# Two-layer RMSNorm, gated FFN and windowed attention, gMLP and pooling mixer

A Trainium2 kernel in raw Bass for eight cores, and a series of changes to it. Each change is traced through the code, then its result is given.

Each core keeps 18 blocks of 128 tokens in `X` and applies norms, feed-forward parts and mixers to halves of at most nine blocks, in tiles of at most three. The code does not issue instructions directly: `P.add` records tasks for TensorE, ScalarE, VectorE, Pool and the sync queue, and a scheduler later orders and emits them. A task names what it reads and writes as `Res` objects or as `Handle` slots of small pools, and `add` turns these names into `deps` edges to earlier tasks. The eight PSUM banks are two exclusive pools, `pF` and `pG`, and weights are streamed into the four slots of `FW` and the two of `MW`. Each compute engine has one semaphore, and DMA loads and stores have their own.

## The inputs

The reference program's inputs, by name, type and shape, before any split over the cores:

~~~text
x: float32 [2, 8192, 1024]
ffn1_norm: float32 [2, 1024]
ffn1_w_gate: float32 [2, 1024, 2816]
ffn1_w_up: float32 [2, 1024, 2816]
ffn1_w_down: float32 [2, 2816, 1024]
mix_norm: float32 [2, 1024]
w_in: float32 [2, 1024, 1536]
attn_sinks: float32 [2, 8]
gmlp_v_norm: float32 [2, 256]
gmlp_w_s: float32 [2, 4, 128, 128]
gmlp_b: float32 [2, 4, 128]
pool_w: float32 [2, 4, 64, 64]
pool_scale: float32 [2, 256]
w_out: float32 [2, 1024, 1024]
ffn2_norm: float32 [2, 1024]
ffn2_w_gate: float32 [2, 1024, 2816]
ffn2_w_up: float32 [2, 1024, 2816]
ffn2_w_down: float32 [2, 2816, 1024]
final_norm: float32 [1024]
~~~

## The kernel

This version passes the check below. Parts that the changes do not touch are left out, as marked.

~~~python
import contextlib
import numpy as np
import concourse.bass as bass
import concourse.mybir as mybir
from concourse.bass_utils import run_bass_kernel_spmd
F32 = mybir.dt.float32
BF16 = mybir.dt.bfloat16
AF = mybir.ActivationFunctionType
ALU = mybir.AluOpType
AX = mybir.AxisListType
ENGS = ("pe", "act", "dve", "pool", "sp")
D = 1024
DFF = 2816
NFC = DFF // 128
DEPTH = 2
SEQ = 8192
BATCH = 2
NCORES = 8
OWN = 2048
HALO = 256
T = OWN + HALO
NB = T // 128
OWNB = HALO // 128
SPLIT = 9
HT = 9 * 128
MXB = 3
MXT = MXB * 128
EPS = 1e-6
QUARTERS = [6, 6, 5, 5]
NCV = 78
HEAD_PERM = [0, 4, 1, 5, 2, 6, 3, 7]
MASKV = -1.0e30
NFRONT = 6
FILLS = 2
SKEW = 2
NWS = 4
NMS = 2
TABLE = {"silu": 18, "tanh": 0, "exp": 0, "gelu": 11, "sqrt": 3}
HAS_TANH = (0, 11, 18)
class Res:
    __slots__ = ("writer", "readers")
    def __init__(self):
        self.writer = None
        self.readers = []
class Handle:
    __slots__ = ("pool", "i", "res", "users", "left", "order")
    def __init__(self, pool):
        self.pool = pool
        self.i = None
        self.res = Res()
        self.users = []
        self.left = 0
class BufPool:
    def __init__(self, n, exclusive=False):
        self.n = n
        self.exclusive = exclusive
        self.cur = [None] * n
        self.sems = None
        self.queue = []
        self.turn = 0
    def new(self):
        return Handle(self)
class Task:
    __slots__ = ("id", "eng", "instrs", "deps", "dur", "cls", "sem", "opens", "handles", "func",
                 "start", "fin", "idx", "val", "nleft", "outs", "nbytes", "lag", "xpose")
class Prog:
    def __init__(self, nc):
        self.nc = nc
        self.tasks = []
        self.n_dma_sem = 0
        self.cls = 1
    def new_dma_sem(self):
        self.n_dma_sem += 1
        return self.n_dma_sem - 1
    def add(self, eng, instrs, dur, rd=(), wr=(), func=None, sem=None, nbytes=0, cls=None, lag=0.0, xpose=False, after=()):
        t = Task()
        t.id = len(self.tasks)
        t.eng, t.instrs, t.dur, t.func, t.sem, t.nbytes = eng, list(instrs), dur, func, sem, nbytes
        t.cls = self.cls if cls is None else cls
        t.lag = lag
        t.xpose = xpose
        t.opens, t.handles = [], []
        deps = set()
        def plain(x, write):
            if isinstance(x, Handle):
                if not x.users:
                    t.opens.append(x)
                    x.order = len(x.pool.queue)
                    x.pool.queue.append(x)
                if t not in x.users:
                    x.users.append(t)
                    t.handles.append(x)
                write = write or x.pool.exclusive
                x = x.res
            if write:
                if x.writer is not None:
                    deps.add(x.writer)
                deps.update(x.readers)
                x.writer = t
                x.readers = []
            else:
                if x.writer is not None:
                    deps.add(x.writer)
                x.readers.append(t)
        for x in rd:
            plain(x, False)
        for x in wr:
            plain(x, True)
        deps.update(after)
        deps.discard(t)
        t.deps = deps
        t.outs = []
        t.start = t.fin = None
        self.tasks.append(t)
        return t
# ... lines 116 to 235 left out
    def emit(self, finals):
# ... lines 237 to 265 left out
        with contextlib.ExitStack() as st:
            esem = {e: st.enter_context(nc.semaphore("s_" + e)) for e in ENGS if e != "sp"}
            dsem = [st.enter_context(nc.semaphore("d%d" % i)) for i in range(self.n_dma_sem)]
# ... lines 269 to 284 left out
            def _(e):
                run("pe", e)
            @block.scalar
            def _(e):
                run("act", e)
            @block.vector
            def _(e):
                run("dve", e)
            @block.gpsimd
            def _(e):
                run("pool", e)
            @block.sync
            def _(e):
                run("sp", e)
                for t in finals:
                    e.wait_ge(dsem[t.sem], t.val)
def split_tiles(b0, b1, mx=MXB):
    n = b1 - b0
    k = -(-n // mx)
    base, rem = divmod(n, k)
    out = []
    b = b0
    for i in range(k):
        s = base + (1 if i < rem else 0)
        out.append((b, b + s))
        b += s
    return out
def t_mm(*ns):
    return sum(max(n / 2400.0 + 0.0025, 0.056) for n in ns)
def t_act(n, ap=0):
    return 0.19 + 0.093 * ap + n / 1200.0
def t_dve(n):
    return 0.15 + n / 960.0
def t_pool(n):
    return 0.19 + n * 0.0017
def build_program():
    nc = bass.Bass("TRN2", target_bir_lowering=False)
    def din(name, shape):
        return nc.dram_tensor(name, list(shape), F32, kind="ExternalInput").ap()
# ... lines 324 to 335 left out
    out_d = nc.dram_tensor("out", [128, OWN // 128, 8, 128], F32, kind="ExternalOutput").ap()
    with contextlib.ExitStack() as st:
        def sb(name, shape, dt):
            return st.enter_context(nc.sbuf_tensor("s_" + name, list(shape), dt))
        X = sb("X", [128, NB, 8, 128], F32)
        H = sb("H", [128, 8, T], BF16)
        aT = sb("aT", [128, max(QUARTERS), HT], BF16)
        FW = sb("FW", [128, NWS, 2048], BF16)
        MW = sb("MW", [128, NMS, 2048], BF16)
        QT = sb("QT", [128, 4, HT], BF16)
        KP = sb("KP", [128, 2, HT + 128], BF16)
        VP = sb("VP", [128, 10, 2, 128], BF16)
        GUT = sb("GUT", [128, 2, HT], BF16)
        GVN = sb("GVN", [128, 9, 256], BF16)
# ... lines 350 to 359 left out
        smb = sb("smb", [128, 4, 16], F32)
        gst = sb("gst", [128, 16], F32)
        t16 = sb("t16", [128, 16], F32)
        cvec = sb("cvec", [128, NCV], F32)
# ... lines 364 to 366 left out
        WT = sb("WT", [128, 512], BF16)
        biasB = sb("biasB", [128, 256], F32)
        BD = sb("BD", [128, 256], BF16)
        masks = sb("masks", [128, 512], BF16)
        onesm = sb("onesm", [128, 128], BF16)
        epsc = sb("epsc", [128, 2], F32)
        PS = st.enter_context(nc.psum_tensor("PS", [128, 8, 512], F32))
        P = Prog(nc)
        pF = BufPool(4, exclusive=True)
        pG = BufPool(4, exclusive=True)
        pFW = BufPool(NWS)
        pFW.sems = [P.new_dma_sem() for _ in range(NWS)]
        pMW = BufPool(NMS)
        pMW.sems = [P.new_dma_sem() for _ in range(NMS)]
        pst = BufPool(2)
        psq = BufPool(2)
        pacc = BufPool(1)
        pE = BufPool(2)
        pPm = BufPool(2)
        pPm.sems = [P.new_dma_sem() for _ in range(2)]
        pPTs = BufPool(8)
        ptg = BufPool(3)
        psm = BufPool(4)
        def fb(h):
            return PS[:, h.i, :]
        def gb(h):
            return PS[:, 4 + h.i, :]
        rX = [[Res() for _ in range(8)] for _ in range(NB)]
        rH = [[Res() for _ in range(8)] for _ in range(NB)]
        rA = {}
        rQ, rGU, rKP, rVP, rGV = {}, {}, {}, {}, {}
        rPT = [Res()] * 2
        rdT = [Res()] * 2
        rcar, rgst, rt16 = Res(), Res(), Res()
        def rs(d, *keys):
            out = []
            for k in keys:
                if k not in d:
                    d[k] = Res()
                out.append(d[k])
            return out
        rc, rcb, rks, rcv, reps, rvng, rbias, rWT, rBD, rmk = [Res() for _ in range(10)]
        def I(name, *a, **kw):
            return lambda e: getattr(e, name)(*a, **kw)
        def mm(out, lhsT, rhs, start, stop):
            return lambda e: e.matmul(out(), lhsT=lhsT(), rhs=rhs(), start=start, stop=stop)
        def xs(a0, a1, k):
            return X[:, a0:a1, k, :]
        def tv(ap):
            return ap.rearrange("p (b t) -> p b t", t=128)
        tiles0 = split_tiles(0, SPLIT) + split_tiles(SPLIT, NB)
        loads = []
        xsem = [P.new_dma_sem() for _ in tiles0]
        def load_x(i, k0, k1, after=()):
            b0, b1 = tiles0[i]
            return P.add("sp", [I("dma_start", out=X[:, b0:b1, k0:k1, :], in_=xT_d[:, b0:b1, k0:k1, :])], 0.1,
                         wr=[rX[b][k] for b in range(b0, b1) for k in range(k0, k1)],
                         sem=xsem[i] if k0 == 0 else P.new_dma_sem(), nbytes=512 * (b1 - b0) * 128 * (k1 - k0) * 0.6, after=after)
        P.add("dve", [I("memset", epsc[:, 0:1], EPS)], 0.2, wr=[reps])
        P.add("sp", [I("dma_start", out=cvec[:], in_=cvec_d)], 0.1, wr=[rcv], sem=P.new_dma_sem(), nbytes=40000)
        x0 = [load_x(0, 0, 4), load_x(0, 4, 8)]
        xa = [load_x(i, 0, 8) for i in (1, 2)]
        P.add("dve", [I("memset", onesm[:], 1.0 / D)], 0.2, wr=[rks])
        P.add("act", [lambda e: e.activation(out=epsc[:, 1:2], in_=epsc[:, 0:1], func=AF.Sqrt)], 0.25, rd=[reps], wr=[Res()], func="sqrt", cls=0)
        gate = {1: x0, 2: xa[0:1], 3: xa[1:2]}
        def rest(w3):
            P.add("sp", [
                I("dma_start", out=poolc[:], in_=poolc_d),
            ], 0.1, rd=[rcv], wr=[rc], sem=P.new_dma_sem(), nbytes=20000, after=[w3])
            for i in range(3, len(tiles0)):
                load_x(i, 0, 8, after=[w3])
        def consts_layer(l):
            after = [t for t in P.tasks if t.sem == "ring"][7:8] if l == 0 else []
            P.add("sp", [I("dma_start", out=vng[:], in_=vng_d[:, l * 256:(l + 1) * 256])], 0.1, wr=[rvng], sem=P.new_dma_sem(), nbytes=131072, after=after)
            P.add("sp", [I("dma_start", out=biasB[:], in_=biasB_d[:, l * 256:(l + 1) * 256])], 0.1, wr=[rbias], sem=P.new_dma_sem(), nbytes=131072, after=after)
            P.add("pool", [I("dma_start", out=WT[:], in_=wsT_d[:, l * 512:(l + 1) * 512])], 1.0, wr=[rWT], sem=P.new_dma_sem(), nbytes=131072, after=after)
            P.add("pool", [I("dma_start", out=BD[:], in_=poolbd_d[:, l * 256:(l + 1) * 256])], 1.0, wr=[rBD], sem=P.new_dma_sem(), nbytes=65536, after=after)
            P.add("pool", [lambda e: e.affine_select(out=WT[:].rearrange("p (a i) -> p a i", i=128), in_=WT[:].rearrange("p (a i) -> p a i", i=128),
                                                     pattern=[[0, 4], [1, 128]], compare_op=ALU.is_ge, fill=0.0, base=0, channel_multiplier=-1)],
                  2.0, wr=[rWT])
            if l == 0:
                P.add("pool", [I("dma_start", out=masks[:], in_=masks_d)], 1.0, wr=[rmk], sem=P.new_dma_sem(), nbytes=131072, after=after)
                P.add("dve", [I("tensor_scalar", out=nsink[:], in0=cvec[:, 62:78], scalar1=-1.0, scalar2=None, op0=ALU.mult)],
                      0.2, rd=[rcv], wr=[rcb])
                P.add("dve", [I("memset", KP[64:128, 0, :], 0.0), I("memset", KP[0:64, 1, :], 0.0),
                              I("memset", VP[:, :, 0, 64:128], 0.0), I("memset", VP[:, :, 1, 0:64], 0.0)], 3.0, wr=[rcb])
        def cv(col, n=1):
            return cvec[:, col:col + n]
        def norm_tile(b0, b1, gcol, dst, dres, cls=0, direct=False):
            t0, t1 = b0 * 128, b1 * 128
            NT = t1 - t0
            def square(i):
                q = psq.new()
                P.add("act", [lambda e, : e.activation(out=sqb[:, q.i, :, 0:NT].rearrange("p k (b t) -> p b k t", t=128),
                                                                in_=X[:, b0:b1, 2 * i:2 * i + 2, :], func=AF.Square)],
                      t_act(2 * NT), rd=[rX[b][k] for b in range(b0, b1) for k in (2 * i, 2 * i + 1)], wr=[q], cls=cls)
                return q
            def lane(ap):
                return ap[:, :, 0:NT]
            if direct:
                h = pG.new()
                for i in range(4):
                    q = square(i)
                    P.add("pe", [mm(lambda: gb(h)[:, 0:NT], lambda: onesm[:], lambda q=q, j=j: sqb[:, q.i, j, 0:NT],
                                    i == 0 and j == 0, i == 3 and j == 1) for j in range(2)],
                          t_mm(NT, NT), rd=[q, rks], wr=[h], cls=cls)
            else:
                ac = pacc.new()
                q0 = square(0)
                q1 = square(1)
                P.add("pool", [lambda e: e.tensor_tensor(out=lane(accb), in0=lane(sqb[:, q0.i, :, :]), in1=lane(sqb[:, q1.i, :, :]), op=ALU.add)],
                      t_pool(2 * NT), rd=[q0, q1], wr=[ac], cls=cls)
                for i in (2, 3):
                    q = square(i)
                    P.add("pool", [lambda e, q=q: e.tensor_tensor(out=lane(accb), in0=lane(accb), in1=lane(sqb[:, q.i, :, :]), op=ALU.add)],
                          t_pool(2 * NT), rd=[q], wr=[ac], cls=cls)
                r = psq.new()
                P.add("pool", [lambda e: e.tensor_tensor(out=sqb[:, r.i, 0, 0:NT], in0=accb[:, 0, 0:NT], in1=accb[:, 1, 0:NT], op=ALU.add)],
                      t_pool(NT), rd=[ac], wr=[r], cls=cls)
                h = pG.new()
                P.add("pe", [mm(lambda: gb(h)[:, 0:NT], lambda: onesm[:], lambda: sqb[:, r.i, 0, 0:NT], True, True)],
                      t_mm(NT), rd=[r, rks], wr=[h], cls=cls)
            P.add("act", [lambda e: e.activation(out=gb(h)[:, 0:NT], in_=gb(h)[:, 0:NT], func=AF.Sqrt, bias=epsc[:, 0:1], scale=1.0)],
                  t_act(NT, 1), rd=[reps], wr=[h], func="sqrt", cls=cls)
            P.add("dve", [lambda e: e.reciprocal(out=gb(h)[:, 0:NT], in_=gb(h)[:, 0:NT])], 0.15 + NT / 160.0, wr=[h], cls=cls)
            for k in range(8):
                P.add("dve", [lambda e, k=k: e.scalar_tensor_tensor(out=dst(k), in0=xs(b0, b1, k), scalar=cv(gcol + k),
                                                                     in1=tv(gb(h)[:, 0:NT]), op0=ALU.mult, op1=ALU.mult)],
                      t_dve(NT), rd=[h, rcv] + [rX[b][k] for b in range(b0, b1)], wr=dres(k), cls=cls)
        def norm_half(b0, b1, gcol, direct=False):
            for (a0, a1) in split_tiles(b0, b1):
                norm_tile(a0, a1, gcol, lambda k, a0=a0, a1=a1: tv(H[:, k, a0 * 128:a1 * 128]),
                          lambda k, a0=a0, a1=a1: [rH[b][k] for b in range(a0, a1)], direct=direct)
        def ffn(fid, hb0, b0, b1, mode, tail=None):
            tl = split_tiles(b0, b1)
            def gate_up(w, j, a0, a1):
                t0, t1 = a0 * 128, a1 * 128
                NT = t1 - t0
                l0, l1 = t0 - hb0 * 128, t1 - hb0 * 128
                hres = [rH[b][k] for b in range(a0, a1) for k in range(8)]
                g, u = pF.new(), pF.new()
                def proj(ps, o):
                    P.add("pe", [mm(lambda: fb(ps)[:, 0:NT], lambda k=k: FW[:, w.i, o + k * 128:o + (k + 1) * 128],
                                    lambda k=k: H[:, k, t0:t1], k == 0, k == 7) for k in range(8)],
                          t_mm(*[NT] * 8), rd=[w] + hres, wr=[ps])
                proj(g, 0)
                proj(u, 1024)
                s = pst.new()
                ra = rs(rA, *[(j, b - hb0) for b in range(a0, a1)])
                if mode == "silu":
                    P.add("act", [lambda e: e.activation(out=stm[:, s.i, 0:NT], in_=fb(g)[:, 0:NT], func=AF.Silu)],
                          t_act(NT), rd=[g], wr=[s], func="silu")
                else:
                    P.add("act", [lambda e: e.activation(out=stm[:, s.i, 0:NT], in_=fb(g)[:, 0:NT], func=AF.Tanh, scale=0.5)],
                          t_act(NT), rd=[g], wr=[s], func="tanh")
                    P.add("dve", [lambda e: e.scalar_tensor_tensor(
                        out=stm[:, s.i, 0:NT], in0=stm[:, s.i, 0:NT], scalar=1.0, in1=fb(g)[:, 0:NT],
                        op0=ALU.add, op1=ALU.mult)], t_dve(NT), rd=[g], wr=[s])
                P.add("dve", [lambda e: e.tensor_tensor(
                    out=aT[:, j, l0:l1], in0=stm[:, s.i, 0:NT], in1=fb(u)[:, 0:NT], op=ALU.mult)],
                    t_dve(NT), rd=[s, u], wr=ra)
            def down(w, d, G, a0, a1):
                t0, t1 = a0 * 128, a1 * 128
                NT = t1 - t0
                l0, l1 = t0 - hb0 * 128, t1 - hb0 * 128
                o = pF.new()
                w0 = (d % 2) * G * 128
                P.add("pe", [mm(lambda: fb(o)[:, 0:NT], lambda j=j: FW[:, w.i, w0 + j * 128:w0 + (j + 1) * 128],
                                lambda j=j: aT[:, j, l0:l1], j == 0, j == G - 1) for j in range(G)],
                      t_mm(*[NT] * G), rd=[w] + rs(rA, *[(j, b - hb0) for j in range(G) for b in range(a0, a1)]), wr=[o])
                P.add("dve", [lambda e: e.scalar_tensor_tensor(
                    out=xs(a0, a1, d), in0=tv(fb(o)[:, 0:NT]), scalar=0.5 if mode == "silu" else 0.25,
                    in1=xs(a0, a1, d), op0=ALU.mult, op1=ALU.add)],
                    t_dve(NT), rd=[o], wr=[rX[b][d] for b in range(a0, a1)])
            def load_gu(c):
                w = pFW.new()
                first = fid == 0 and hb0 == 0
                t = P.add("pool", [lambda e: e.dma_start(out=FW[:, w.i, :], in_=wgu_d[fid, c])], 1.0,
                          wr=[w], sem="ring", nbytes=128 * 4096, lag=0.5, after=gate.get(c, ()) if first else ())
                if first and c == 3:
                    rest(t)
                return w
            def load_dn(d, c0, G):
                w = pFW.new()
                P.add("pool", [lambda e: e.dma_start(
                    out=FW[:, w.i, 0:2 * G * 128].rearrange("p (d n) -> p d n", d=2),
                    in_=wdn_d[fid, d:d + 2, :, c0 * 128:(c0 + G) * 128].rearrange("d p n -> p d n"))], 1.0,
                    wr=[w], sem="ring", nbytes=128 * G * 512, lag=0.5)
                return w
            c0 = 0
            for G in QUARTERS:
                for j in range(G):
                    w = load_gu(c0 + j)
                    for (a0, a1) in tl:
                        gate_up(w, j, a0, a1)
                if tail and c0 + G == NFC:
                    ws = [load_dn(d, c0, G) for d in range(0, 8, 2)]
                    for (a0, a1) in tail:
                        for d in range(8):
                            down(ws[d // 2], d, G, a0, a1)
                        final([(a0, a1)], True)
                    return
                for d in range(8):
                    if d % 2 == 0:
                        w = load_dn(d, c0, G)
                    for (a0, a1) in tl:
                        down(w, d, G, a0, a1)
                c0 += G
        def mixer(l, zb0, zb1, ob0, base, first):
            P.cls = 0
            tl = split_tiles(zb0, zb1)
            def hr(a0, a1):
                return [rH[b][k] for b in range(a0, a1) for k in range(8)]
            def yr(b, m0, m1):
                return [rH[b][k] for k in range(m0, m1)]
            def load(src):
                w = pMW.new()
                t0 = [t for t in P.tasks if t.sem == "ring"][3:4]
                P.add("pool", [lambda e: e.dma_start(out=MW[:, w.i, :], in_=src)], 1.0,
                      wr=[w], sem="ring", nbytes=128 * 4096, lag=0.3, after=t0)
                return w
            def zmm(w, o, a0, x0, a1):
                g = pG.new()
                N = a1 * 128 - x0
                P.add("pe", [mm(lambda: gb(g)[:, 0:N], lambda k=k: MW[:, w.i, o + k * 128:o + (k + 1) * 128],
                                lambda k=k: H[:, k, x0:a1 * 128], k == 0, k == 7) for k in range(8)],
                      t_mm(*[N] * 8), rd=[w] + hr(a0, a1), wr=[g])
                return g, N
            def k_tile(w, a0, a1):
                g, N = zmm(w, 0, a0, a0 * 128, a1)
                x0, x1 = (a0 - base) * 128, (a1 - base) * 128
                P.add("act", [lambda e, hh=hh: e.activation(out=KP[hh * 64:(hh + 1) * 64, hh, x0:x1],
                                                            in_=gb(g)[hh * 64:(hh + 1) * 64, 0:N], func=AF.Copy) for hh in range(2)],
                      2 * t_act(N), rd=[g, rcb], wr=rs(rKP, *range(a0 - base, a1 - base)))
            def v_block(w, b):
                g = pG.new()
                P.add("pe", [mm(lambda: gb(g)[:, 0:128], lambda k=k: H[:, k, b * 128:(b + 1) * 128],
                                lambda k=k: MW[:, w.i, 1024 + k * 128:1024 + (k + 1) * 128], k == 0, k == 7) for k in range(8)],
                      t_mm(*[128] * 8), rd=[w] + hr(b, b + 1), wr=[g])
                P.add("dve", [lambda e, hh=hh: e.tensor_copy(out=VP[:, b - base, hh, hh * 64:(hh + 1) * 64],
                                                             in_=gb(g)[:, hh * 64:(hh + 1) * 64]) for hh in range(2)],
                      2 * t_dve(64), rd=[g, rcb], wr=rs(rVP, b - base))
            def q_tile(w, o, c, a0, a1):
                g, N = zmm(w, o, a0, a0 * 128, a1)
                x0, x1 = (a0 - ob0) * 128, (a1 - ob0) * 128
                P.add("act", [lambda e: e.activation(out=QT[:, c, x0:x1], in_=gb(g)[:, 0:N], func=AF.Copy, scale=0.125)],
                      t_act(N), rd=[g, rcb], wr=rs(rQ, *[(c, b - base) for b in range(a0, a1)]))
            def u_tile(w, i, a0, a1):
                g, N = zmm(w, i * 1024, a0, a0 * 128, a1)
                x0, x1 = (a0 - ob0) * 128, (a1 - ob0) * 128
                P.add("act", [lambda e: e.activation(out=GUT[:, i, x0:x1], in_=gb(g)[:, 0:N], func=AF.Gelu_apprx_tanh)],
                      t_act(N), rd=[g], wr=rs(rGU, *[(i, b - base) for b in range(a0, a1)]), func="gelu")
            def gv_tile(w, a0, a1):
                nb = a1 - a0
                gls = [ptg.new() for _ in range(nb)]
                def one(i, b, gl):
                    g = pG.new()
                    P.add("pe", [mm(lambda: gb(g)[:, 0:256], lambda k=k: H[:, k, b * 128:(b + 1) * 128],
                                    lambda k=k: MW[:, w.i, k * 256:(k + 1) * 256], k == 0, k == 7) for k in range(8)],
                          t_mm(*[256] * 8), rd=[w] + hr(b, b + 1), wr=[g])
                    P.add("act", [lambda e: e.activation(out=tgb[:, gl.i, :], in_=gb(g)[:, 0:256], func=AF.Gelu_apprx_tanh)],
                          t_act(256), rd=[g], wr=[gl], func="gelu")
                    P.add("act", [lambda e: e.activation(out=gb(g)[:, 256:512], in_=tgb[:, gl.i, :], func=AF.Square,
                                                         accum_out=gst[:, i:i + 1])],
                          t_act(256) + 0.1, rd=[gl], wr=[rgst, g])
                def nrm(i, b, gl):
                    P.add("dve", [lambda e: e.scalar_tensor_tensor(
                        out=GVN[:, b - ob0, :], in0=tgb[:, gl.i, :], scalar=gst[:, 8 + i:9 + i], in1=vng[:],
                        op0=ALU.mult, op1=ALU.mult)], t_dve(256) * 1.2, rd=[rgst, gl, rvng], wr=rs(rGV, b - ob0))
                for i in range(nb):
                    one(i, a0 + i, gls[i])
                P.add("act", [lambda e: e.activation(out=gst[:, 4:4 + nb], in_=gst[:, 0:nb], func=AF.Sqrt, bias=epsc[:, 0:1], scale=1.0 / 256)],
                      t_act(3, 1), rd=[reps], wr=[rgst], func="sqrt")
                P.add("dve", [lambda e: e.reciprocal(out=gst[:, 8:8 + nb], in_=gst[:, 4:4 + nb])], 0.18, wr=[rgst])
                for i in range(nb):
                    nrm(i, a0 + i, gls[i])
            def pool_tile(z, c, a0, a1):
                o0 = max(a0, ob0)
                t0 = a0 * 128
                NT = (a1 - a0) * 128
                x0 = max(o0 * 128 - 32, t0)
                off = x0 - t0
                U = 16 + NT
                ulo = 16 + (o0 - a0) * 128
                no = NT - (o0 - a0) * 128
                tp = t_pool(no + 12)
                g, N = z
                if a0 > zb0 or not first:
                    P.add("pool", [lambda e: e.tensor_copy(out=PTt[:, 0, 0:16], in_=carry[:, c, :])], 0.25, rd=[rcar], wr=[rPT[c]])
                P.add("act", [lambda e: e.activation(out=PTt[:, 0, 16 + off:16 + off + N], in_=gb(g)[:, 0:N], func=AF.Copy)],
                      t_act(N), rd=[g], wr=[rPT[c]])
                P.add("pool", [lambda e: e.tensor_copy(out=carry[:, c, :], in_=PTt[:, 0, NT:NT + 16])], 0.25, rd=[rPT[c]], wr=[rcar])
                SA, SB = pE.new(), pE.new()
                def ev(h):
                    return Eb[:, h.i, :, :].rearrange("p i k -> p (i k)")
                lo = ulo - 14
                P.add("pool", [lambda e: e.tensor_tensor(out=ev(SA)[:, lo:U], in0=PTt[:, 0, lo:U], in1=PTt[:, 0, lo - 1:U - 1], op=ALU.add)],
                      tp, rd=[rPT[c]], wr=[SA, SB])
                def padd(o, i, lo, sh):
                    P.add("pool", [lambda e: e.tensor_tensor(out=ev(o)[:, lo:U], in0=ev(i)[:, lo:U], in1=ev(i)[:, lo - sh:U - sh], op=ALU.add)],
                          tp, rd=[i], wr=[o])
                padd(SB, SA, ulo - 12, 2)
                if c == 1:
                    padd(SA, SB, ulo - 8, 4)
                    padd(SB, SA, ulo, 8)
                def diff(p0, p1, S):
                    P.add("dve", [lambda e: e.scalar_tensor_tensor(
                        out=dT[p0:p1, 0, ulo - 16:NT], in0=ev(S)[p0:p1, ulo:U],
                        scalar=cvec[p0:p1, 60 + c:61 + c], in1=PTt[p0:p1, 0, ulo:U], op0=ALU.mult, op1=ALU.subtract)],
                          t_dve(no) * 1.3, rd=[S, rPT[c], rc], wr=[rdT[c]])
                    if o0 <= OWNB < a1:
                        u0 = 16 + (OWNB - a0) * 128
                        P.add("dve", [lambda e: e.tensor_tensor(
                            out=t16[p0:p1, :], in0=ev(S)[p0:p1, u0:u0 + 16],
                            in1=poolc[p0:p1, c * 16:(c + 1) * 16], op=ALU.mult)], 0.2, rd=[S, rc], wr=[rt16])
                        P.add("dve", [lambda e: e.tensor_tensor(out=dT[p0:p1, 0, u0 - 16:u0], in0=t16[p0:p1, :],
                                                                in1=PTt[p0:p1, 0, u0:u0 + 16], op=ALU.subtract)], 0.2, rd=[rt16, rPT[c]], wr=[rdT[c]])
                diff(0, 64, SA)
                diff(64, 128, SB)
                P.add("pe", [mm(lambda: gb(g)[:, 0:no], lambda: BD[:, c * 128:(c + 1) * 128],
                                lambda: dT[:, 0, ulo - 16:NT], True, True)], t_mm(no), rd=[rdT[c], rBD], wr=[g])
                P.add("act", [lambda e: e.activation(out=H[:, 6 + c, o0 * 128:a1 * 128], in_=gb(g)[:, 0:no],
                                                     func=AF.Copy, scale=cv(56 + l * 2 + c))],
                      t_act(no, 1), rd=[g, rc], wr=[r for b in range(o0, a1) for r in yr(b, 6 + c, 7 + c)])
            def unit(b, ty, gi, pt):
                mk = masks[:, 256:512] if b == OWNB else masks[:, 0:256]
                q0, q1 = (b - ob0) * 128, (b - ob0 + 1) * 128
                k0, k1 = (b - base - 1) * 128, (b - base + 1) * 128
                s, E, pm, sm = pG.new(), pE.new(), pPm.new(), psm.new()
                def S3():
                    return gb(s).rearrange("p (i k) -> p i k", i=2)
                def sv(a, n=2):
                    return smb[:, sm.i, a:a + n]
                sc = l * 8 + gi * 4 + ty * 2
                P.add("pe", [mm(lambda i=i: gb(s)[:, i * 256:(i + 1) * 256], lambda i=i: QT[:, 2 * gi + i, q0:q1],
                                lambda: KP[:, ty, k0:k1], True, True) for i in range(2)],
                      t_mm(256, 256), rd=rs(rQ, (2 * gi, b - base), (2 * gi + 1, b - base)) + rs(rKP, b - base - 1, b - base), wr=[s])
                P.add("dve", [lambda e: e.tensor_tensor(out=S3(), in0=S3(), in1=mk.unsqueeze(1).broadcast_to([128, 2, 256]), op=ALU.add)],
                      t_dve(512), rd=[rmk], wr=[s])
                P.add("dve", [lambda e: e.tensor_reduce(out=sv(0), in_=S3(), axis=AX.X, op=ALU.max, negate=True)],
                      t_dve(512), rd=[s], wr=[sm])
                P.add("dve", [lambda e: e.tensor_tensor(out=sv(2), in0=sv(0), in1=nsink[:, sc:sc + 2], op=ALU.min)],
                      0.1, rd=[rcb], wr=[sm])
                P.add("dve", [lambda e: e.tensor_tensor(out=sv(4), in0=sv(2), in1=nsink[:, sc:sc + 2], op=ALU.subtract)],
                      0.1, rd=[rcb], wr=[sm])
                P.add("act", [lambda e, i=i: e.activation(out=Eb[:, E.i, i, :], in_=gb(s)[:, i * 256:(i + 1) * 256], func=AF.Exp,
                                                          bias=sv(2 + i, 1), scale=1.0, accum_out=sv(6 + i, 1)) for i in range(2)]
                      + [lambda e: e.activation(out=sv(8), in_=sv(4), func=AF.Exp)],
                      2 * (t_act(256, 1) + 0.1) + 0.25, rd=[s], wr=[E, sm], func="exp")
                P.add("dve", [lambda e: e.tensor_tensor(out=sv(10), in0=sv(6), in1=sv(8), op=ALU.add)], 0.1, wr=[sm])
                P.add("dve", [lambda e: e.reciprocal(out=sv(12), in_=sv(10))], 0.18, wr=[sm])
                P.add("pool", [lambda e: e.tensor_tensor(out=Pm[:, pm.i, :].rearrange("p (k i j) -> p i k j", k=2, i=2),
                                                         in0=Eb[:, E.i, :, :].rearrange("p i (k j) -> p i k j", k=2),
                                                         in1=sv(12).unsqueeze(2).unsqueeze(3).broadcast_to([128, 2, 2, 128]), op=ALU.mult)],
                      t_pool(512), rd=[E, sm], wr=[pm])
                P.add("sp", [lambda e: e.dma_start_transpose(out=PTs[:, pt.i, :, :], in_=Pm[:, pm.i, :])], 1.2,
                      rd=[pm], wr=[pt], sem=pm, xpose=True)
            def pv(b, gi, pts, o):
                P.add("pe", [mm(lambda: gb(o)[:, gi * 256:(gi + 1) * 256], lambda ty=ty, kb=kb: VP[:, b - base - 1 + kb, ty, :],
                                lambda ty=ty, kb=kb: PTs[:, pts[ty].i, 2 * kb:2 * kb + 2, :].rearrange("p i q -> p (i q)"),
                                ty == 0 and kb == 0, ty == 1 and kb == 1) for ty in range(2) for kb in range(2)],
                      t_mm(*[256] * 4), rd=pts + rs(rVP, b - base - 1, b - base), wr=[o], lag=3.0)
                if gi == 1:
                    P.add("act", [lambda e: e.activation(out=H[:, 0:4, b * 128:(b + 1) * 128],
                                                         in_=gb(o).rearrange("p (c q) -> p c q", c=4), func=AF.Copy)],
                          t_act(512), rd=[o], wr=yr(b, 0, 4))
                    gmlp(b)
            def gmlp(b):
                q0, q1 = (b - ob0) * 128, (b - ob0 + 1) * 128
                g, tg = pG.new(), ptg.new()
                P.add("pe", [mm(lambda h=h: gb(g)[:, h * 128:(h + 1) * 128], lambda h=h: GVN[:, b - ob0, (h // 2) * 128:(h // 2 + 1) * 128],
                                lambda h=h: WT[:, h * 128:(h + 1) * 128], True, True) for h in range(4)],
                      t_mm(*[128] * 4), rd=rs(rGV, b - ob0) + [rWT], wr=[g])
                def bias(hh):
                    P.add("dve", [lambda e: e.tensor_tensor(
                        out=tgb[hh * 64:(hh + 1) * 64, tg.i, :].rearrange("p (c q) -> p c q", c=2),
                        in0=gb(g)[hh * 64:(hh + 1) * 64, :].rearrange("p (c h q) -> p c h q", c=2, h=2)[:, :, hh, :],
                        in1=biasB[hh * 64:(hh + 1) * 64, :].rearrange("p (c q) -> p c q", c=2), op=ALU.add)],
                          t_dve(256), rd=[g, rbias], wr=[tg])
# ... lines 746 to 750 left out
            def wout(w, d, a0, a1):
                t0, t1 = a0 * 128, a1 * 128
                NT = t1 - t0
                g = pG.new()
                w0 = (d % 2) * 1024
                P.add("pe", [mm(lambda: gb(g)[:, 0:NT], lambda m=m: MW[:, w.i, w0 + m * 128:w0 + (m + 1) * 128],
                                lambda m=m: H[:, m, t0:t1], m == 0, m == 7) for m in range(8)],
                      t_mm(*[NT] * 8), rd=[w] + hr(a0, a1), wr=[g])
                P.add("dve", [lambda e: e.tensor_tensor(out=xs(a0, a1, d), in0=tv(gb(g)[:, 0:NT]), in1=xs(a0, a1, d), op=ALU.add)],
                      t_dve(NT), rd=[g], wr=[rX[b][d] for b in range(a0, a1)])
# ... lines 761 to 823 left out
        finals = []
        def final(tl, direct=False):
            for (a0, a1) in tl:
                t0, t1 = a0 * 128, a1 * 128
                norm_tile(a0, a1, 48, lambda k, a0=a0, a1=a1: xs(a0, a1, k), lambda k, a0=a0, a1=a1: [rX[b][k] for b in range(a0, a1)], cls=0, direct=direct)
                for k in range(0, 8, 4):
                    finals.append(P.add("sp", [I("dma_start", out=out_d[:, a0 - OWNB:a1 - OWNB, k:k + 4, :], in_=X[:, a0:a1, k:k + 4, :])], 0.1,
                                        rd=[rX[b][j] for b in range(a0, a1) for j in range(k, k + 4)], sem=P.new_dma_sem(),
                                        nbytes=2048 * (t1 - t0)))
# ... lines 833 to 854 left out
    def stack(a, b):
        return np.stack([inp[a][0], inp[b][0], inp[a][1], inp[b][1]]).astype(f)
# ... lines 857 to 865 left out
    def piece(l, cols):
        n = len(cols)
        return w_in[l][:, cols].reshape(8, 128, n).transpose(1, 0, 2).reshape(128, 8 * n)
# ... lines 869 to 946 left out
_NC_CACHE = {}
# ... lines 948 to 966 left out
~~~

## The check

Each version is built for the chip and then run in the instruction-level simulator with its race detector on. The run must end, and the outputs must be finite and agree with the reference within bounds. A version can fail by a data race (a PSUM bank conflict among them), a semaphore race, a deadlock, NaN or inf, wrong values, a read of memory that it has not written, or a refusal by the build. The simulator fills memory that was never written with NaN and refuses most reads of bytes that still belong to an earlier tile.

## Change 1, to the kernel above

~~~diff
--- before.py
+++ after.py
@@ -35,7 +35,7 @@
 SKEW = 2
 NWS = 4
 NMS = 2
-TABLE = {"silu": 18, "tanh": 0, "exp": 0, "gelu": 11, "sqrt": 3}
+TABLE = {"silu": 18, "tanh": 0, "exp": 0, "gelu": 11, "ln": 6}
 HAS_TANH = (0, 11, 18)
 class Res:
     __slots__ = ("writer", "readers")
@@ -427,7 +427,7 @@
         x0 = [load_x(0, 0, 4), load_x(0, 4, 8)]
         xa = [load_x(i, 0, 8) for i in (1, 2)]
         P.add("dve", [I("memset", onesm[:], 1.0 / D)], 0.2, wr=[rks])
-        P.add("act", [lambda e: e.activation(out=epsc[:, 1:2], in_=epsc[:, 0:1], func=AF.Sqrt)], 0.25, rd=[reps], wr=[Res()], func="sqrt", cls=0)
+        P.add("act", [lambda e: e.activation(out=epsc[:, 1:2], in_=epsc[:, 0:1], func=AF.Ln)], 0.25, rd=[reps], wr=[Res()], func="ln", cls=0)
         gate = {1: x0, 2: xa[0:1], 3: xa[1:2]}
         def rest(w3):
             P.add("sp", [
@@ -486,9 +486,10 @@
                 h = pG.new()
                 P.add("pe", [mm(lambda: gb(h)[:, 0:NT], lambda: onesm[:], lambda: sqb[:, r.i, 0, 0:NT], True, True)],
                       t_mm(NT), rd=[r, rks], wr=[h], cls=cls)
-            P.add("act", [lambda e: e.activation(out=gb(h)[:, 0:NT], in_=gb(h)[:, 0:NT], func=AF.Sqrt, bias=epsc[:, 0:1], scale=1.0)],
-                  t_act(NT, 1), rd=[reps], wr=[h], func="sqrt", cls=cls)
-            P.add("dve", [lambda e: e.reciprocal(out=gb(h)[:, 0:NT], in_=gb(h)[:, 0:NT])], 0.15 + NT / 160.0, wr=[h], cls=cls)
+            P.add("act", [lambda e: e.activation(out=gb(h)[:, 0:NT], in_=gb(h)[:, 0:NT], func=AF.Ln, bias=epsc[:, 0:1], scale=1.0)],
+                  t_act(NT, 1), rd=[reps], wr=[h], func="ln", cls=cls)
+            P.add("act", [lambda e: e.activation(out=gb(h)[:, 0:NT], in_=gb(h)[:, 0:NT], func=AF.Exp, scale=-0.5)],
+                  t_act(NT), wr=[h], func="ln", cls=cls)
             for k in range(8):
                 P.add("dve", [lambda e, k=k: e.scalar_tensor_tensor(out=dst(k), in0=xs(b0, b1, k), scalar=cv(gcol + k),
                                                                      in1=tv(gb(h)[:, 0:NT]), op0=ALU.mult, op1=ALU.mult)],
@@ -635,9 +636,10 @@
                         op0=ALU.mult, op1=ALU.mult)], t_dve(256) * 1.2, rd=[rgst, gl, rvng], wr=rs(rGV, b - ob0))
                 for i in range(nb):
                     one(i, a0 + i, gls[i])
-                P.add("act", [lambda e: e.activation(out=gst[:, 4:4 + nb], in_=gst[:, 0:nb], func=AF.Sqrt, bias=epsc[:, 0:1], scale=1.0 / 256)],
-                      t_act(3, 1), rd=[reps], wr=[rgst], func="sqrt")
-                P.add("dve", [lambda e: e.reciprocal(out=gst[:, 8:8 + nb], in_=gst[:, 4:4 + nb])], 0.18, wr=[rgst])
+                P.add("act", [lambda e: e.activation(out=gst[:, 4:4 + nb], in_=gst[:, 0:nb], func=AF.Ln, bias=epsc[:, 0:1], scale=1.0 / 256)],
+                      t_act(3, 1), rd=[reps], wr=[rgst], func="ln")
+                P.add("act", [lambda e: e.activation(out=gst[:, 8:8 + nb], in_=gst[:, 4:4 + nb], func=AF.Exp, scale=-0.5)],
+                      t_act(3), wr=[rgst], func="ln")
                 for i in range(nb):
                     nrm(i, a0 + i, gls[i])
             def pool_tile(z, c, a0, a1):
~~~

The change replaces each square root and reciprocal, in `norm_tile` and `gv_tile`, by an `AF.Ln` task and an `AF.Exp` task with scale -0.5, and swaps the `sqrt` entry of `TABLE` for `ln`. Two things are to be checked: whether every `func` name still in use has its entry in `TABLE`, and whether each Exp runs after its Ln and before the readers of `gb(h)` and `gst`.

After the diff `TABLE` holds `silu`, `tanh`, `exp`, `gelu` and `ln`. The early activation into `epsc[:, 1:2]`, the `norm_tile` task and the `gv_tile` task carried `func="sqrt"`, and all three now say `func="ln"`. Both new Exp tasks say `func="ln"` too. The feed-forward part uses `silu` or `tanh`, `u_tile` and `gv_tile` use `gelu`, and `unit` uses `exp`. Each of these names finds its key, and one table set holds both ln and exp.

In `norm_tile` the last matmul task, the Ln and the Exp are three tasks with `wr=[h]`. For a write, `add` runs `deps.add(x.writer)` and then `x.writer = t`, and it drops no edge between tasks of one engine. The order is matmul, Ln, Exp, and the eight `scalar_tensor_tensor` tasks with `rd=[h, rcv]` follow the Exp. In `gv_tile`, `rgst` chains the Squares on columns 0 up, Ln on 4 up, Exp on 8 up, then `nrm`, which reads `gst[:, 8 + i:9 + i]`. With EPS added the Ln argument is positive, so exp(-0.5 ln v) is the finite reciprocal root.

Verdict: it passes the check.

Result: the version passed the check.

## Change 2, to the kernel above

~~~diff
--- before.py
+++ after.py
@@ -635,9 +635,10 @@
                         op0=ALU.mult, op1=ALU.mult)], t_dve(256) * 1.2, rd=[rgst, gl, rvng], wr=rs(rGV, b - ob0))
                 for i in range(nb):
                     one(i, a0 + i, gls[i])
-                P.add("act", [lambda e: e.activation(out=gst[:, 4:4 + nb], in_=gst[:, 0:nb], func=AF.Sqrt, bias=epsc[:, 0:1], scale=1.0 / 256)],
-                      t_act(3, 1), rd=[reps], wr=[rgst], func="sqrt")
-                P.add("dve", [lambda e: e.reciprocal(out=gst[:, 8:8 + nb], in_=gst[:, 4:4 + nb])], 0.18, wr=[rgst])
+                P.add("dve", [lambda e: e.tensor_scalar(out=gst[:, 4:4 + nb], in0=gst[:, 0:nb], scalar1=1.0 / 256, scalar2=EPS, op0=ALU.mult, op1=ALU.add)],
+                      0.18, wr=[rgst])
+                P.add("pool", [lambda e: e.tensor_tensor(out=gst[:, 8:8 + nb], in0=gst[:, 4:4 + nb], in1=epsc[:, 1:2].broadcast_to([128, nb]), op=ALU.pow)],
+                      0.3, rd=[reps], wr=[rgst])
                 for i in range(nb):
                     nrm(i, a0 + i, gls[i])
             def pool_tile(z, c, a0, a1):
~~~

The change computes the `gv_tile` reciprocal root with a `tensor_scalar` on the Vector engine and a `pow` on Pool, whose exponent operand is `epsc[:, 1:2]`. Two things are to be checked: whether `epsc[:, 1:2]` holds -0.5 when `pow` reads it, and whether every write of `epsc[:, 1:2]` is ordered against that read by a resource that both tasks name.

The first `memset` fills `epsc[:, 0:1]` with EPS = 1e-6. Column `epsc[:, 1:2]` is written by the early activation with `func=AF.Sqrt` of column 0, which gives 0.001. The diff puts no -0.5 there. `pow` therefore computes v to the power 0.001: for v from 1e-6 to 1 that is 0.986 to 1, where the reciprocal root runs from 1000 to 1. `nrm` multiplies `tgb` by `gst[:, 8 + i:9 + i]`, so `GVN` holds values that are almost not normalised, and the matmuls of `gmlp` carry them on.

The Sqrt task names `rd=[reps], wr=[Res()]`, a fresh object that `pow` cannot name. `pow` names `reps`, whose writer is the `memset`. No resource that both name orders the two. It does not hide the first: `pow` follows the ScalarE Squares through `rgst`, and their count on `s_act` covers a Sqrt issued ahead of them, so 0.001 is read; ahead of that write the column is unwritten. Neither order supplies -0.5, and the output values are wrong.

Verdict: it gives wrong values.

Result: the version gave wrong values.

~~~text
output 0 (2, 8192, 1024): relative error 9.224e-02 (under 2e-2 is asked for); farthest at (1, 6897, 965): 1.5071529150009155 for 0.8050960302352905
~~~

## Change 3, on top of change 1

~~~diff
--- before.py
+++ after.py
@@ -486,10 +486,9 @@
                 h = pG.new()
                 P.add("pe", [mm(lambda: gb(h)[:, 0:NT], lambda: onesm[:], lambda: sqb[:, r.i, 0, 0:NT], True, True)],
                       t_mm(NT), rd=[r, rks], wr=[h], cls=cls)
-            P.add("act", [lambda e: e.activation(out=gb(h)[:, 0:NT], in_=gb(h)[:, 0:NT], func=AF.Ln, bias=epsc[:, 0:1], scale=1.0)],
-                  t_act(NT, 1), rd=[reps], wr=[h], func="ln", cls=cls)
-            P.add("act", [lambda e: e.activation(out=gb(h)[:, 0:NT], in_=gb(h)[:, 0:NT], func=AF.Exp, scale=-0.5)],
-                  t_act(NT), wr=[h], func="ln", cls=cls)
+            P.add("act", [lambda e: e.activation(out=gb(h)[:, 0:NT], in_=gb(h)[:, 0:NT], func=AF.Ln, bias=epsc[:, 0:1], scale=1.0),
+                          lambda e: e.activation(out=gb(h)[:, 0:NT], in_=gb(h)[:, 0:NT], func=AF.Exp, scale=-0.5)],
+                  2 * t_act(NT, 1), rd=[reps], wr=[h], func="ln", cls=cls)
             for k in range(8):
                 P.add("dve", [lambda e, k=k: e.scalar_tensor_tensor(out=dst(k), in0=xs(b0, b1, k), scalar=cv(gcol + k),
                                                                      in1=tv(gb(h)[:, 0:NT]), op0=ALU.mult, op1=ALU.mult)],
@@ -636,10 +635,9 @@
                         op0=ALU.mult, op1=ALU.mult)], t_dve(256) * 1.2, rd=[rgst, gl, rvng], wr=rs(rGV, b - ob0))
                 for i in range(nb):
                     one(i, a0 + i, gls[i])
-                P.add("act", [lambda e: e.activation(out=gst[:, 4:4 + nb], in_=gst[:, 0:nb], func=AF.Ln, bias=epsc[:, 0:1], scale=1.0 / 256)],
-                      t_act(3, 1), rd=[reps], wr=[rgst], func="ln")
-                P.add("act", [lambda e: e.activation(out=gst[:, 8:8 + nb], in_=gst[:, 4:4 + nb], func=AF.Exp, scale=-0.5)],
-                      t_act(3), wr=[rgst], func="ln")
+                P.add("act", [lambda e: e.activation(out=gst[:, 4:4 + nb], in_=gst[:, 0:nb], func=AF.Ln, bias=epsc[:, 0:1], scale=1.0 / 256),
+                              lambda e: e.activation(out=gst[:, 8:8 + nb], in_=gst[:, 4:4 + nb], func=AF.Exp, scale=-0.5)],
+                      2 * t_act(3, 1), rd=[reps], wr=[rgst], func="ln")
                 for i in range(nb):
                     nrm(i, a0 + i, gls[i])
             def pool_tile(z, c, a0, a1):
~~~

The change merges each Ln and Exp pair, in `norm_tile` and in `gv_tile`, into one ScalarE task of two instructions. Two things are to be checked: whether each Exp in `norm_tile` reads `gb(h)` only after the Ln's write of it has landed, and whether each Exp in `gv_tile` reads `gst[:, 4:4 + nb]` only after the Ln's write of it has landed.

In `norm_tile` the Ln writes `gb(h)[:, 0:NT]`, up to 384 columns of one PSUM bank, and the Exp reads the same columns. Both now stand in one instruction list. `add` collects edges per task and runs `deps.discard(t)`, so a task never depends on itself, and no wait can be derived between its two members. The Exp follows the Ln on ScalarE's queue by issue order alone. The Trainium skill, page "VectorE: DVE Perf Modes", says that consecutive operations of one engine need a semaphore for a read-after-write, and gives a stale ScalarE accumulator output as a case. The Exp's read of PSUM is not ordered after the Ln's write.

In `gv_tile` the Ln writes `gst[:, 4:4 + nb]`, at most three columns, and the Exp reads them from within the same task. `wr=[rgst]` gives edges only to other tasks, so this is a second fault. The matmuls of `gv_tile` read `H` through `hr`, and `H` is written by the tasks that follow a `norm_tile` pair. The PSUM pair is therefore met first, as a data race.

Verdict: it fails with a data race.

Result: the version failed with a data race.

~~~text
RaceCondition: Single-core race (core 0)
READ(PS) without proper synchronization with prior op WRITE(PS) which is Activation instruction #6, but this READ is only synchronized with Activation instructions through #5.
Prior Instruction I-18608 : ACT Activation out=[dt.float32@PS_set+2048:[[4096, 128], [1, 384]]] in=[dt.float32@PS_set+2048:[[4096, 128], [1, 384]], dt.float32@s_epsc_set:[[2, 128], [1, 1]], 1, 0] func=ActivationFunctionType.Ln 
Current Instruction I-18609 : ACT Activation out=[dt.float32@PS_set+2048:[[4096, 128], [1, 384]]] in=[dt.float32@PS_set+2048:[[4096, 128], [1, 384]], 0, -0.5, 0] func=ActivationFunctionType.Exp  update:S[s_act]++1
~~~

## Change 4, on top of change 1

~~~diff
--- before.py
+++ after.py
@@ -636,10 +636,9 @@
                         op0=ALU.mult, op1=ALU.mult)], t_dve(256) * 1.2, rd=[rgst, gl, rvng], wr=rs(rGV, b - ob0))
                 for i in range(nb):
                     one(i, a0 + i, gls[i])
-                P.add("act", [lambda e: e.activation(out=gst[:, 4:4 + nb], in_=gst[:, 0:nb], func=AF.Ln, bias=epsc[:, 0:1], scale=1.0 / 256)],
-                      t_act(3, 1), rd=[reps], wr=[rgst], func="ln")
-                P.add("act", [lambda e: e.activation(out=gst[:, 8:8 + nb], in_=gst[:, 4:4 + nb], func=AF.Exp, scale=-0.5)],
-                      t_act(3), wr=[rgst], func="ln")
+                P.add("act", [lambda e: e.activation(out=gst[:, 4:4 + nb], in_=gst[:, 0:nb], func=AF.Ln, bias=epsc[:, 0:1], scale=1.0 / 256),
+                              lambda e: e.activation(out=gst[:, 8:8 + nb], in_=gst[:, 4:4 + nb], func=AF.Exp, scale=-0.5)],
+                      2 * t_act(3, 1), rd=[reps], wr=[rgst], func="ln")
                 for i in range(nb):
                     nrm(i, a0 + i, gls[i])
             def pool_tile(z, c, a0, a1):
~~~

The change merges the Ln and Exp of `gv_tile` into one ScalarE task of two instructions and leaves the pair in `norm_tile` as separate tasks. Two things are to be checked: whether the Exp reads `gst[:, 4:4 + nb]` only after the Ln's write has landed, and whether a wait on the merged task's completion makes `gst[:, 8:8 + nb]` ready for `nrm`.

The merged task holds two activations. The Ln reads `gst[:, 0:nb]` and writes `gst[:, 4:4 + nb]`; the Exp reads `gst[:, 4:4 + nb]` and writes `gst[:, 8:8 + nb]`. In the version it starts from these were two tasks, and `wr=[rgst]` on each made the second depend on the first. Now `rgst` is named once. `add` compares a task with earlier tasks and runs `deps.discard(t)`, so no edge joins the two instructions and nothing waits on `s_act` between them. The Trainium skill, page "ScalarE: Activation LUTs", gives an overlap of about 93 ns for back-to-back ACTIVATEs. With at most three columns the Exp's whole read falls near its start. It is not ordered after the Ln's write of `gst`.

`nrm` has `rd=[rgst, gl, rvng]`, and the writer of `rgst` is the merged task, whose last instruction is the Exp. Waiting for that task makes `gst[:, 8:8 + nb]` complete for the Vector engine. That edge lies outside the pair and cannot order its inside, so the kernel has a data race on `gst`.

Verdict: it fails with a data race.

Result: the version failed with a data race.

~~~text
RaceCondition: Single-core race (core 0)
READ(s_gst) without proper synchronization with prior op WRITE(s_gst) which is Activation instruction #172, but this READ is only synchronized with Activation instructions through #171.
Prior Instruction I-19080 : ACT Activation out=[dt.float32@s_gst_set+4:[[16, 128], [1, 2]]] in=[dt.float32@s_gst_set:[[16, 128], [1, 2]], dt.float32@s_epsc_set:[[2, 128], [1, 1]], 0.00390625, 0] func=ActivationFunctionType.Ln 
Current Instruction I-19081 : ACT Activation out=[dt.float32@s_gst_set+8:[[16, 128], [1, 2]]] in=[dt.float32@s_gst_set+4:[[16, 128], [1, 2]], 0, -0.5, 0] func=ActivationFunctionType.Exp  update:S[s_act]++1
~~~

## Change 5, to the kernel above

~~~diff
--- before.py
+++ after.py
@@ -421,14 +421,14 @@
             b0, b1 = tiles0[i]
             return P.add("sp", [I("dma_start", out=X[:, b0:b1, k0:k1, :], in_=xT_d[:, b0:b1, k0:k1, :])], 0.1,
                          wr=[rX[b][k] for b in range(b0, b1) for k in range(k0, k1)],
-                         sem=xsem[i] if k0 == 0 else P.new_dma_sem(), nbytes=512 * (b1 - b0) * 128 * (k1 - k0) * 0.6, after=after)
+                         sem=xsem[i] if k0 == 0 else P.new_dma_sem(), nbytes=512 * (b1 - b0) * 128 * (k1 - k0) * 0.72, after=after)
         P.add("dve", [I("memset", epsc[:, 0:1], EPS)], 0.2, wr=[reps])
         P.add("sp", [I("dma_start", out=cvec[:], in_=cvec_d)], 0.1, wr=[rcv], sem=P.new_dma_sem(), nbytes=40000)
         x0 = [load_x(0, 0, 4), load_x(0, 4, 8)]
         xa = [load_x(i, 0, 8) for i in (1, 2)]
         P.add("dve", [I("memset", onesm[:], 1.0 / D)], 0.2, wr=[rks])
         P.add("act", [lambda e: e.activation(out=epsc[:, 1:2], in_=epsc[:, 0:1], func=AF.Sqrt)], 0.25, rd=[reps], wr=[Res()], func="sqrt", cls=0)
-        gate = {1: x0, 2: xa[0:1], 3: xa[1:2]}
+        gate = {0: x0[0:1], 1: x0[1:2], 2: xa[0:1], 3: xa[0:1]}
         def rest(w3):
             P.add("sp", [
                 I("dma_start", out=poolc[:], in_=poolc_d),
~~~

The change raises the byte estimate in `load_x` and rewrites `gate`, so that `load_gu` loads 0, 1 and 3 wait on other input loads than before. Two things are to be checked: whether every reader of `X` is ordered after its load by `rX` independently of `gate`, and whether the new edges, together with those of `rest`, leave the `sp` and `pool` queues free of a cycle.

`load_x` names `rX[b][k]` in `wr` for every block and chunk that it fills. The Squares in `norm_tile` and the `scalar_tensor_tensor` tasks name the same entries in `rd`, and `add` makes the load's task their writer edge. In the printed code `gate` enters only as `after` of the `FW` loads, so no reader of `X` relied on it. The 0.72 goes into `nbytes`, an estimate; the `out` and `in_` of the DMA are the same.

`x0` and `xa` are four `sp` loads into fresh `rX` entries with an empty `after`, so they wait for no Pool task. `load_gu` 0 and 1 now follow the two halves of `x0`, and 2 and 3 follow `xa[0]`. These four loads take the `NWS = 4` slots of `FW`. `rest` is still called at `c == 3`, and its `poolc` load and `load_x(3)` to `load_x(5)` follow that Pool load. The chain goes `sp`, Pool, `sp` over different tasks, and every `after` entry was created before the task that holds it, so no edge leads back and no circle closes.

Verdict: it passes the check.

Result: the version passed the check.

## Change 6, on top of change 1

~~~diff
--- before.py
+++ after.py
@@ -486,10 +486,9 @@
                 h = pG.new()
                 P.add("pe", [mm(lambda: gb(h)[:, 0:NT], lambda: onesm[:], lambda: sqb[:, r.i, 0, 0:NT], True, True)],
                       t_mm(NT), rd=[r, rks], wr=[h], cls=cls)
-            P.add("act", [lambda e: e.activation(out=gb(h)[:, 0:NT], in_=gb(h)[:, 0:NT], func=AF.Ln, bias=epsc[:, 0:1], scale=1.0)],
-                  t_act(NT, 1), rd=[reps], wr=[h], func="ln", cls=cls)
-            P.add("act", [lambda e: e.activation(out=gb(h)[:, 0:NT], in_=gb(h)[:, 0:NT], func=AF.Exp, scale=-0.5)],
-                  t_act(NT), wr=[h], func="ln", cls=cls)
+            P.add("act", [lambda e: e.activation(out=gb(h)[:, 0:NT], in_=gb(h)[:, 0:NT], func=AF.Ln, bias=epsc[:, 0:1], scale=1.0),
+                          lambda e: e.activation(out=gb(h)[:, 0:NT], in_=gb(h)[:, 0:NT], func=AF.Exp, scale=-0.5)],
+                  2 * t_act(NT, 1), rd=[reps], wr=[h], func="ln", cls=cls)
             for k in range(8):
                 P.add("dve", [lambda e, k=k: e.scalar_tensor_tensor(out=dst(k), in0=xs(b0, b1, k), scalar=cv(gcol + k),
                                                                      in1=tv(gb(h)[:, 0:NT]), op0=ALU.mult, op1=ALU.mult)],
~~~

The change merges the Ln and Exp of `norm_tile` into one ScalarE task of two instructions and leaves the pair in `gv_tile` as separate tasks. Two things are to be checked: whether the Exp reads `gb(h)` only after the Ln's in-place write has landed, and whether the `scalar_tensor_tensor` tasks that read `gb(h)` wait for the Exp's completion.

The matmul with `onesm` leaves the mean square in `gb(h)`. The Ln then reads and writes `gb(h)[:, 0:NT]` in place, and the Exp reads and writes the same columns. The version it starts from had two tasks with `wr=[h]`, so the Exp's `deps` held the Ln. In the merged task `h` is named once, and `deps.discard(t)` leaves no edge from a task to itself. ScalarE gets the Exp directly behind the Ln with no wait on the Ln's completion. The Trainium skill, page "VectorE: DVE Perf Modes", states that a same-engine read-after-write needs a semaphore, and that a ScalarE accumulator output was read stale by the next operation. The in-place PSUM read is not ordered after the Ln's write.

The eight `scalar_tensor_tensor` tasks have `rd=[h, rcv]`, and `pG` is exclusive, so the first takes the merged task as its writer and each later one follows the one before. They wait for the Exp, the last instruction of the list. That protects the readers outside the task, while the pair inside it is a data race on PSUM.

Verdict: it fails with a data race.

Result: the version failed with a data race.

~~~text
RaceCondition: Single-core race (core 0)
READ(PS) without proper synchronization with prior op WRITE(PS) which is Activation instruction #6, but this READ is only synchronized with Activation instructions through #5.
Prior Instruction I-18611 : ACT Activation out=[dt.float32@PS_set+2048:[[4096, 128], [1, 384]]] in=[dt.float32@PS_set+2048:[[4096, 128], [1, 384]], dt.float32@s_epsc_set:[[2, 128], [1, 1]], 1, 0] func=ActivationFunctionType.Ln 
Current Instruction I-18612 : ACT Activation out=[dt.float32@PS_set+2048:[[4096, 128], [1, 384]]] in=[dt.float32@PS_set+2048:[[4096, 128], [1, 384]], 0, -0.5, 0] func=ActivationFunctionType.Exp  update:S[s_act]++1
~~~
